# A change to a kernel

A Trainium2 kernel in raw Bass. Each change is traced through the code before it is run; then its result is given, and at the end why.

## The inputs

From the reference program:

~~~python
D_MODEL = 1024
BATCH = 1
SEQ = 256
DEPTH = 2
BRANCH_WIDTH = 512
N_BRANCHES = 3
SWA_Q_HEADS = 8
SWA_KV_HEADS = 2
SWA_GROUP = SWA_Q_HEADS // SWA_KV_HEADS
SWA_HEAD_DIM = BRANCH_WIDTH // SWA_Q_HEADS
WINDOW = 128
N_BUCKETS = 32
MAX_DISTANCE = 128
CONV_CHANNELS = BRANCH_WIDTH
CONV_WIDTH = 31
MLA_HEADS = 8
MLA_Q_RANK = 256
MLA_KV_RANK = 128
MLA_NOPE_DIM = 64
MLA_ROPE_DIM = 32
MLA_V_DIM = BRANCH_WIDTH // MLA_HEADS
ROPE_THETA = 10000.0
Q_BLOCK = 128
D_FF = 4 * D_MODEL
EPS = 1e-6
NEG_INF = -1e30
IN_SPLIT_SIZES = (
    SWA_Q_HEADS * SWA_HEAD_DIM,
    SWA_KV_HEADS * SWA_HEAD_DIM,
    SWA_KV_HEADS * SWA_HEAD_DIM,
    2 * CONV_CHANNELS,
    MLA_Q_RANK,
    MLA_KV_RANK,
    MLA_ROPE_DIM,
    N_BRANCHES * D_MODEL,
)
IN_COLS = sum(IN_SPLIT_SIZES)
IN_SPLIT_POINTS = tuple(sum(IN_SPLIT_SIZES[: i + 1]) for i in range(len(IN_SPLIT_SIZES) - 1))
DEPTH_2 = 1
GRID_W = 64
CTX_LEN = 256
H_RET = 4
RET_DK = 128
RET_DV = 128
RET_W = H_RET * RET_DV
def setup_inputs(seed=0):
    out = dict(first_inputs(seed))
    for name, value in second_inputs(seed + 1).items():
        if name != "x":
            out[name + "_2"] = value
    return out
def setup_inputs(seed=0):
    import zlib
    import numpy as np
    out = dict(_drawn_inputs(seed))
    spreads = {}
    factors = {'swa_sinks': 5.902,
     'g_q_norm': 4.025,
     'g_kv_norm': 3.303,
     'b_conv_ln': 3.579,
     'norm_mix_post_2': 4.203,
     'norm_ffn_post_2': 6.246,
     'gdn_a_log_2': 2.812,
     'ret_gn_w_2': 4.008,
     'gdn_norm_w_2': 4.677}
    for name, (base, spread) in spreads.items():
        noise = np.random.default_rng([zlib.crc32(name.encode()), seed]).standard_normal(out[name].shape)
        drawn = base * np.exp(spread * noise) if base else spread * noise
        out[name] = jnp.asarray(drawn.astype(out[name].dtype))
    for name, factor in factors.items():
        out[name] = (out[name] * factor).astype(out[name].dtype)
    return out
~~~

## The kernel

This version passes the check below. Parts that the changes do not touch are left out, as marked.

~~~python
from contextlib import ExitStack
import numpy as np
import concourse.bass as bass
import concourse.mybir as mybir
ALU = mybir.AluOpType
ACT = mybir.ActivationFunctionType
AX = mybir.AxisListType
F32 = mybir.dt.float32
I32 = mybir.dt.int32
F32R = mybir.dt.float32r
P = 128
D = 1024
T = 256
KT = D // P
# ... lines 15 to 17 left out
HEADS = 8
# ... lines 19 to 27 left out
RH = 4
C = 128
EXPERTS = 64
# ... lines 31 to 81 left out
CP = {}
# ... lines 83 to 92 left out
def tables():
# ... lines 94 to 125 left out
    inv = (np.float32(10000.0) ** (-np.arange(32, dtype=np.float32) / np.float32(32))).astype(np.float32)
# ... lines 127 to 140 left out
def build(nc, stream, experts, params_once, params_layer, consts, positions, ctx_t, x_t, small, wt_rows, out):
    with ExitStack() as ctx:
# ... lines 143 to 146 left out
        ps = ctx.enter_context(nc.psum_tensor("ps", [P, 8, 512], F32))
# ... lines 148 to 152 left out
        xT = sb("xT", [P, KT, T])
# ... lines 154 to 158 left out
        modT = sb("modT", [P, 48, 2])
        def carve(at_, *dims):
            n = int(np.prod(dims))
            v = arena[:, at_:at_ + n]
            if len(dims) == 1:
                return v
            names = "abc"[:len(dims)]
            return v.rearrange(f"p ({' '.join(names)}) -> p {' '.join(names)}", **dict(zip(names, dims)))
# ... lines 167 to 197 left out
        bias = sb("bias", [P, HEADS, 384])
# ... lines 199 to 219 left out
        def T_(name, n=None, start=0):
            return cst[:, CP[name] + start:CP[name] + start + n]
# ... lines 222 to 301 left out
        MOD_FIRST, MIX_FIRST = 4, 6
# ... lines 303 to 323 left out
        def copy_bias_tile(act, i):
            act.wait_ge(s_bf, i + 1)
            nc.scalar.copy(bias_tile(i), ps[:, 2 + i, :]).then_inc(s_bc, 1)
# ... lines 327 to 340 left out
        def load_bias(sp):
            sp.wait_ge(s_bs, 16 * 6 * QG)
            sp.dma_start(bias[:, :, :], bias_rows).then_inc(s_bl, 16)
        c2 = carve(0, CP_COLS - CP_FIRST)
        hT = carve(2820, KT, 2 * T)
# ... lines 346 to 352 left out
        gkT = carve(19244, RH, 2 * T)
        gqT = carve(21292, RH, T)
        gkt = carve(22316, 4, RH, C)
        gvt = carve(24364, 4, RH, C)
# ... lines 357 to 365 left out
        buf = [[carve(12036 + 3072 * d + 512 * n, RH, C) for n in range(6)] for d in range(2)]
        AT, MT, X, XT, U, PT = range(6)
        state = [carve(18180 + 512 * d, RH, C) for d in range(2)]
        r_prev = [[carve(12036 + 512 * (2 * d + s), RH, C) for s in range(2)] for d in range(2)]
        r_ks = [carve(14084, RH, C), hT[:, 4:8, 0:C]]
        r_qs = [carve(14596, RH, T), carve(15620, RH, T)]
        r_dm = carve(16644, RH, C)
# ... lines 373 to 379 stand in the diff
        mo = carve(16132, KT, T)
        oh = carve(18180, 2, RH, C)
        stat3 = carve(8964, 2 * T)
        h2T = carve(2820, KT, T)
# ... lines 384 to 415 left out
        part = [work[0:EXPERTS, 612 + n:613 + n] for n in range(4)]
# ... lines 417 to 428 left out
        def C2(name, n=C, start=0):
            o = CP[name] - CP_FIRST + start
            return c2[:, o:o + n]
        la = sm[:, 0:32].rearrange("p (t c) -> p t c", t=4)
        beta = sm[:, 32:64].rearrange("p (t c) -> p t c", t=4)
# ... lines 434 to 443 left out
        gpost = sm[:, 224:232]
        gffn = sm[:, 232:240]
# ... lines 446 to 449 left out
        be = [sm[:, 328 + 4 * d:332 + 4 * d] for d in range(2)]
        ksc = sm[:, 336:340]
        tmp_b = sm[:, 340:372].rearrange("p (t c) -> p t c", t=4)
        STEPS = [(q, s) for q in range(2) for s in range(2)]
        def tile_of(q, s, d):
            return 2 * q + (s if d == 0 else 1 - s)
        RET_STEPS = [(q, s, d) for q, s in STEPS[:3] for d in range(2)]
        F2 = ["fin", "cnorm", "m0", "xnorm"] + [f"m{i}" for i in range(1, MOD_FIRST)] + ["mt0"] + [f"rk{t}" for t in range(4)] + [f"rv{t}" for t in range(4)]
        F2 += [f"gk{h}" for h in range(4)] + [f"gv{h}" for h in range(4)] + ["gab"]
        F2 += ["rq2", "rq3", "gqA", "gqB", "m4", "m5"] + [f"l2k{h}" for h in range(4)] + ["m6", "m7", "l2qA", "l2qB", "mt1"]
        F2 += ["m8", "m9", "m10", "m11", "mt2", "rkv000", "rkv001", "krT2", "krT3", "rkv010", "rkv011", "qrT2", "qrT3", "rkv100", "rkv101"]
# ... lines 461 to 478 stand in the diff
        full2 = [sem(f"result_full_{b}") for b in range(8)]
        free2 = [sem(f"result_free_{b}") for b in range(8)]
        events = {name: sem(name) for name in (
            "squares", "modulated", "unit_squares", "heads_ready",
# ... lines 483 to 522 left out
        def E_(name):
            return events[name]
        def b2(name):
            return F2_AT[name] % 8
        def bank2(name, *dims):
            v = ps[:, b2(name), :]
            return v if not dims else v.rearrange("p (a b) -> p a b", a=dims[0])
        def room(pe, name):
            if F2_AT[name] >= 8:
                pe.wait_ge(free2[b2(name)], F2_AT[name] // 8)
        def got(eng, name):
            eng.wait_ge(full2[b2(name)], F2_AT[name] // 8 + 1)
        def read(eng, name):
            eng.sem_inc(free2[b2(name)], 1)
        def over(a, shape):
            return a.broadcast_to(shape)
        def heads_col(a, n=C):
            return a.rearrange("p (h o) -> p h o", o=1).broadcast_to([P, a.shape[1], n])
        def heads_row(a, h=RH):
            return a.rearrange("p (o n) -> p o n", o=1).broadcast_to([P, h, a.shape[1]])
        def second_tensor(pe):
# ... lines 544 to 546 left out
            def mul(o, lhs, rhs, start, stop, **kw):
                mm = nc.tensor.matmul(o, lhs, rhs, start=start, stop=stop, **kw)
                if pend and start and not stop:
                    mm.then_inc(used[pend.pop()], 1)
                return mm
            def take():
                c = chunk_at[0]
                chunk_at[0] += 1
                pe.wait_ge(landed[c % SLOTS], 16 * (c // SLOTS + 1))
                return slot_raw[c % SLOTS][:, :]
            def spent():
                assert not pend
                pend.append((chunk_at[0] - 1) % SLOTS)
            def done(mm, name):
                mm.then_inc(full2[b2(name)], 1)
            def stats(name, src, nk, n, o=0):
                room(pe, name)
                for k in range(nk):
                    mm = mul(bank2(name)[:, o:o + n], ones_m, src(k), k == 0, k == nk - 1)
                done(mm, name)
            pe.wait_ge(E_("squares"), 1)
# ... lines 568 to 585 left out
            pe.wait_ge(E_("squares"), 2)
# ... lines 587 to 589 left out
            pe.wait_ge(E_("squares"), 3)
# ... lines 591 to 594 left out
            pe.wait_ge(E_("modulated"), 1)
            for nm in ("rk", "rv"):
                w = take()
                for t in range(4):
                    room(pe, f"{nm}{t}")
                    if nm == "rk" and t == 2:
                        pe.wait_ge(E_("normed"), 2)
# ... lines 602 to 625 left out
            def features(names, w, rhs, nk, o=0):
                for i, name in enumerate(names):
                    room(pe, name)
                    for j in range(2):
                        for k in range(nk):
                            a = o + ((2 * i + j) * nk + k) * P
                            mm = mul(bank2(name, 2)[:, j, :], w[:, a:a + P], rhs(k), k == 0, k == nk - 1)
                    done(mm, name)
            xh = lambda k: hT[:, k, T:2 * T]
            features(["gqA", "gqB"], take(), xh, KT)
            spent()
            def unit_sums(names, src, first):
                for i, name in enumerate(names):
                    pe.wait_ge(E_("unit_squares"), first + i)
# ... lines 640 to 654 left out
                    mm = nc.tensor.transpose(bank2(name)[:, h * P:(h + 1) * P], src(h), T_("ident", P))
# ... lines 656 to 701 left out
            def heads4(name, lhs, rhs, more=None):
                room(pe, name)
                for h in range(4):
                    y = bank2(name)[:, h * P:(h + 1) * P]
                    mm = nc.tensor.matmul(y, lhs(h), rhs(h), start=True, stop=more is None)
# ... lines 707 to 725 stand in the diff
                        pe.wait_ge(E_("level_mask"), 2 * (7 * i + n) + d + 1)
# ... lines 727 to 732 stand in the diff
                        if n < 6:
                            heads4(f"XU{n}_{q}{s}{d}", lambda h: B[XT][:, h, :], lambda h: B[U][:, h, :])
                        heads4(f"UX{n}_{q}{s}{d}", lambda h: B[U][:, h, :], lambda h: B[XT][:, h, :])
                for d in range(2):
                    B = buf[d]
# ... lines 738 to 744 left out
                if q:
# ... lines 746 to 749 left out
                    for d in range(2):
# ... lines 751 to 753 left out
                        heads4(f"o{q}{s}{d}", lambda h: B[PT][:, h, :], lambda h: B[MT][:, h, :],
                               (lambda h: B[AT][:, h, :], lambda h: state[d][:, h, :]))
                for d in range(2):
                    B = buf[d]
# ... lines 758 to 788 stand in the diff
        def experts_tensor(pe):
            mm = nc.tensor.matmul
            ones_m = ones[:, :]
            GU, XG, Y, ACC = 0, 1, 2, 4
            def weights_in(n, k):
                return gu[n % IN_RING][:, :].rearrange("p (m k c) -> p k m c", m=4, k=KT)[:, k]
            def weights_out(n, k, half):
# ... lines 796 to 804 stand in the diff
            for t in range(2):
                for n in range(2):
                    for j in range(4):
                        z = nc.tensor.transpose(ps[:, ACC + 2 * t + n, j * P:(j + 1) * P], h2T[:, 4 * n + j, t * P:(t + 1) * P], T_("ident", P))
# ... lines 809 to 823 left out
            mm(ps[:, 3, 192:256], C2("strict_f"), sel[1], start=False, stop=True).then_inc(E_("tables_full"), 1)
            shared_in(1)
            pe.wait_ge(E_("routing"), 2)
            mm(ps[0:64, 2, 0:2], C2("strict_f")[0:64, 0:64], spare_n[0:64, :], start=True, stop=True).then_inc(E_("tables_full"), 1)
# ... lines 828 to 830 left out
                    z = nc.tensor.transpose(ps[:, t, k * P:(k + 1) * P], hid_shared[t][:, k * P:(k + 1) * P], T_("ident", P))
# ... lines 832 to 851 left out
            nc.tensor.transpose(ps[0:UNITS, 2, 0:P], table[:, 0, :], T_("ident", P)).then_inc(E_("tables_full"), 1)
# ... lines 853 to 890 left out
                    z = nc.tensor.transpose(ps[:, GU, k * P:(k + 1) * P], hid[:, k * P:(k + 1) * P], T_("ident", P))
# ... lines 892 to 936 left out
                    z = nc.tensor.transpose(ps[:, k // 2, (k % 2) * T + t * P:(k % 2) * T + (t + 1) * P], y_norm[:, t, k * P:(k + 1) * P], T_("ident", P))
# ... lines 938 to 941 left out
        def second_scalar(act):
# ... lines 943 to 948 left out
            A(sq2[:, :, 0:T], xT[:, :, :], ACT.Square).then_inc(E_("squares"), 1)
            def copy_mod(i):
# ... lines 951 to 953 left out
                nc.scalar.copy(mod_row(i), bank2(f"m{i}")).then_inc(E_("mod_rows"), 1)
                act.wait_ge(E_("mod_rows"), i + 1)
                read(act, f"m{i}")
            act.wait_ge(E_("mean_squares"), 1)
            A(stat2[:, 0:T], stat2[:, 0:T], ACT.Sqrt).then_inc(E_("roots"), 1)
            act.wait_ge(E_("loads2"), 48)
            A(sq2[:, :, T:2 * T], ctxT, ACT.Square).then_inc(E_("squares"), 1)
            act.wait_ge(E_("x_steps"), 1)
            A(sq2[:, :, 0:T], xT[:, :, :], ACT.Square).then_inc(E_("squares"), 1)
            act.wait_ge(E_("mean_squares"), 2)
            A(stat2[:, T:2 * T], stat2[:, T:2 * T], ACT.Sqrt).then_inc(E_("roots"), 1)
            copy_mod(0)
            act.wait_ge(E_("mean_squares"), 3)
            A(stat2[:, 0:T], stat2[:, 0:T], ACT.Sqrt).then_inc(E_("roots"), 1)
            for i in range(1, MOD_FIRST):
                copy_mod(i)
            act.wait_ge(E_("normed"), 1)
            for k in range(KT):
                z = A(hT[:, k, 0:T], hT[:, k, 0:T], ACT.Identity, bias=modT[:, k, 1:2], scale=gmix[:, 0, k:k + 1])
            z.then_inc(E_("modulated"), 1)
# ... lines 974 to 1008 left out
            for h in range(4):
                act.wait_ge(E_("convs"), h + 1)
                link(A(gkT[:, h, :], gkT[:, h, :], ACT.Silu))
                A(gkt[:, h, :, :].rearrange("p h d -> p (h d)"), gkT[:, h, :], ACT.Square).then_inc(E_("unit_squares"), 1)
# ... lines 1013 to 1018 left out
            for i in range(2):
                act.wait_ge(E_("convs"), 2 * i + 10)
                link(A(gqT[:, 2 * i:2 * i + 2, :], gqT[:, 2 * i:2 * i + 2, :], ACT.Silu))
                A(gvt[:, i, :, :].rearrange("p (a h) d -> p a (h d)", a=2), gqT[:, 2 * i:2 * i + 2, :], ACT.Square).then_inc(E_("unit_squares"), 1)
            copy_mod(6)
            copy_mod(7)
            for h in range(6):
                act.wait_ge(E_("mean_squares"), h + 4)
                A(l2[h], l2[h], ACT.Sqrt).then_inc(E_("roots"), 1)
# ... lines 1028 to 1061 left out
            for t in range(4):
                got(act, f"gvt{t}")
                link(nc.scalar.copy(gvt[:, t, :, :], bank2(f"gvt{t}", 4)))
                read(act, f"gvt{t}")
            act.sem_inc(E_("copied"), 1)
# ... lines 1067 to 1072 stand in the diff
                    B = buf[d]
                    act.wait_ge(E_("last"), 2 * i + d + 1)
                    A(eglast[d], glast[d], ACT.Exp)
                    link(A(etail[d], etail[d], ACT.Exp))
# ... lines 1077 to 1082 stand in the diff
                        link(nc.scalar.copy(buf[d][U], bank2(f"U{n}_{q}{s}{d}", 4)))
                        read(act, f"U{n}_{q}{s}{d}")
                        act.sem_inc(E_("u_copied"), 1)
# ... lines 1086 to 1090 left out
                for d in range(2):
                    got(act, f"v{q}{s}{d}")
                    link(nc.scalar.copy(buf[d][MT], bank2(f"v{q}{s}{d}", 4)))
                    read(act, f"v{q}{s}{d}")
                    act.sem_inc(E_("vnew"), 1)
                if q:
                    for d in range(2):
                        got(act, f"Gq{q}{s}{d}")
# ... lines 1099 to 1134 stand in the diff
            act.wait_ge(E_("tables_full"), 1)
            A(rw[:, 0, :, :], ps[:, 2, 0:P].rearrange("p (t e) -> p t e", t=2), ACT.Exp, scale=-1.0).then_inc(E_("router_exp"), 1)
            for i in range(4):
                act.wait_ge(E_("turned"), i + 1)
                nc.scalar.copy(h2_hi[i // 2][:, 512 * (i % 2):512 * (i % 2) + 512], ps[:, 4 + i, :]).then_inc(E_("h2_rounded"), 1)
            for t in range(2):
# ... lines 1141 to 1143 left out
                A(silu_g, ps[:, t, 0:256], ACT.Silu).then_inc(E_("silu_done"), 1)
            def copy_hidden(dst, bank, n):
                act.wait_ge(E_("hidden_turned"), n)
                nc.scalar.copy(dst, ps[:, bank, 0:256].rearrange("p (k s) -> p k s", k=2)).then_inc(E_("hidden_copied"), 1)
            for t in range(2):
                copy_hidden(hidT[:, t, :, :], t, t + 1)
            def copy_gathered(g, i):
                act.wait_ge(E_("gathered"), 4 * g + i + 1)
                nc.scalar.copy(xg[g % 2][:, 2 * i:2 * i + 2, :], ps[:, 1, :].rearrange("p (k s) -> p k s", k=2)).then_inc(E_("gathered_copied"), 1)
            for i in range(4):
                copy_gathered(0, i)
            for i in range(UNITS):
# ... lines 1156 to 1158 left out
                A(silu_g, ps[:, 0, 0:256], ACT.Silu).then_inc(E_("silu_done"), 1)
# ... lines 1160 to 1164 left out
                for half in range(2):
# ... lines 1166 to 1168 left out
                    nc.scalar.copy(y_hi[:, 512 * half:512 * half + 512], ps[:, 2 + half, :]).then_inc(E_("y_by_scalar"), 1)
# ... lines 1170 to 1174 left out
            z.then_inc(E_("squares"), 1)
            act.wait_ge(E_("mean_squares"), 14)
            A(y_scale, y_scale, ACT.Sqrt).then_inc(E_("roots"), 1)
            act.wait_ge(E_("roots"), 14)
            for half in range(2):
                A(y_norm[:, 0, 512 * half:512 * half + 512], ps[:, 4 + half, :], ACT.Identity, scale=y_scale[:, 0:1]).then_inc(E_("y_by_scalar"), 1)
# ... lines 1181 to 1183 left out
        def sync_tail(sp):
# ... lines 1185 to 1197 left out
            for half in range(2):
                sp.wait_ge(E_("x_out"), half + 1)
                sp.dma_start(out[:, 4 * half:4 * half + 4, :], xT[:, 4 * half:4 * half + 4, :]).then_inc(s_out, 16)
# ... lines 1201 to 1216 left out
        def second_vector(dve):
            link = Step(dve, E_("vector_step_2"))
            tt, ts, stt = nc.vector.tensor_tensor, nc.vector.tensor_scalar, nc.vector.scalar_tensor_tensor
            cp, red = nc.vector.tensor_copy, nc.vector.tensor_reduce
            def inv(a, src, n):
                link(ts(a, src, 1.0 / n, EPS, ALU.mult, ALU.add))
# ... lines 1223 to 1225 left out
            nc.vector.reciprocal(stat2[:, 0:T], stat2[:, 0:T]).then_inc(E_("mean_squares"), 1)
            dve.wait_ge(E_("roots"), 1)
# ... lines 1228 to 1230 left out
            dve.sem_inc(E_("x_steps"), 1)
# ... lines 1232 to 1242 left out
            for name, o, n in (("cnorm", T, 2), ("xnorm", 0, 3)):
# ... lines 1244 to 1247 left out
                nc.vector.reciprocal(st, st).then_inc(E_("mean_squares"), 1)
                dve.wait_ge(E_("roots"), n)
# ... lines 1250 to 1254 left out
            dve.sem_inc(E_("normed"), 1)
            for k in range(KT):
                z = ts(hT[:, k, T:2 * T], hT[:, k, T:2 * T], gmix[:, 1, k:k + 1], modT[:, k, 0:1], ALU.mult, ALU.add)
            z.then_inc(E_("normed"), 1)
# ... lines 1259 to 1305 left out
            def scale_keys(n):
# ... lines 1307 to 1310 left out
                tt(r_ks[n % 2], kr[:, tile_of(q, s, d), :, :], heads_col(kdec[:, 4 * d:4 * d + 4]), ALU.mult).then_inc(E_("ret_keys_scaled"), 1)
            units = [f"l2k{h}" for h in range(4)] + ["l2qA", "l2qB"]
            for h, name in enumerate(units):
# ... lines 1314 to 1316 left out
                nc.vector.reciprocal(l2[h], l2[h]).then_inc(E_("mean_squares"), 1)
# ... lines 1318 to 1320 left out
            for h in range(6):
                dve.wait_ge(E_("roots"), h + 4)
# ... lines 1323 to 1382 left out
                z = nc.vector.memset(state[d], 0.0)
            link(z)
            for i, (q, s) in enumerate(STEPS):
# ... lines 1386 to 1395 stand in the diff
                    e = slice(4 * d, 4 * d + 4)
                    g = f"{q}{s}{d}"
                    B = buf[d]
                    tri = heads_row(C2("tri_f" if d == 0 else "tri_b"))
                    got(dve, "Gr" + g)
                    Gr = bank2("Gr" + g, 4)
# ... lines 1402 to 1404 left out
                    link(tt(B[PT], Gr, heads_col(gcol[:, t, e]), ALU.subtract))
                    read(dve, "Gr" + g)
                    dve.sem_inc(E_("last"), 1)
                    link(tt(B[PT], B[PT], tri, ALU.mult))
                    dve.sem_inc(E_("relative"), 1)
# ... lines 1410 to 1434 stand in the diff
                        g = f"{n}_{q}{s}{d}"
                        if n == 0:
                            got(dve, "U" + g)
                            link(tt(B[X], heads_row(T_("ident", P)), bank2("U" + g, 4), ALU.subtract))
                            read(dve, "U" + g)
                            dve.sem_inc(E_("inverse"), 1)
                        if n < 6:
                            lev = "level_f" if d == 0 else "level_b"
# ... lines 1443 to 1451 stand in the diff
                            read(dve, "XU" + g)
# ... lines 1453 to 1467 stand in the diff
                    link(tt(buf[d][X], gkt[:, t, :, :], heads_col(etail[d]), ALU.mult))
                    dve.sem_inc(E_("tail"), 1)
# ... lines 1470 to 1496 left out
            for n, o in enumerate((o_ret, o_gdn)):
# ... lines 1498 to 1507 left out
                nc.vector.reciprocal(r8, r8).then_inc(E_("mean_squares"), 1)
                dve.wait_ge(E_("roots"), n + 10)
                link(tt(o3, o3, col(r8), ALU.mult))
                dve.sem_inc(E_("heads_normed"), 1)
            dve.wait_ge(E_("gates_ready_2"), 1)
            for nm, dst, g, z_ in (("ryT", ryT, "ret_gn", rgT), ("gyT", gyT, "gdn_norm", gzT)):
                for t in range(2):
# ... lines 1515 to 1518 left out
                    read(dve, f"{nm}{t}")
                dve.sem_inc(E_("branch_inputs"), 1)
            dve.wait_ge(E_("gates_ready_2"), 2)
# ... lines 1522 to 1557 stand in the diff
            link(nc.vector.reciprocal(sc, sc))
            rb = vec[:, VP["router_bias"]:VP["router_bias"] + 64].rearrange("p (o e) -> p o e", o=1).broadcast_to([P, 2, 64])
            link(tt(bi, sc, rb, ALU.add))
# ... lines 1561 to 1583 left out
            for i in range(4):
                dve.wait_ge(E_("h2_rounded"), i + 1)
                o = slice(512 * (i % 2), 512 * (i % 2) + 512)
                tt(h2_lo[i // 2][:, o], ps[:, 4 + i, :], h2_hi[i // 2][:, o].bitcast(F32), ALU.subtract).then_inc(E_("h2_rest"), 1)
# ... lines 1588 to 1620 left out
            def hidden(dst, src, bank, weight, n):
# ... lines 1622 to 1624 left out
                else:
                    stt(dst, src, weight, ps[:, bank, 256:512], ALU.mult, ALU.mult).then_inc(E_("expert_hidden_ready"), 1)
# ... lines 1627 to 1672 left out
            spread = lambda a, n: a.rearrange("p (j o) -> p j o", o=1).broadcast_to([P, 16, n])
# ... lines 1674 to 1684 left out
            cp(token_of[0:UNITS, :], ps[0:UNITS, 2, 0:P]).then_inc(E_("routing"), 1)
# ... lines 1686 to 1691 left out
            for i in range(UNITS):
# ... lines 1693 to 1697 left out
                    dve.wait_ge(E_("combined"), i - 1)
                ts(give[i % 2][:, :], token_row, table[:, 0, q:q + 1], None, ALU.is_equal).then_inc(E_("gives_ready"), 1)
                for half in range(2):
# ... lines 1701 to 1707 stand in the diff
            nc.vector.reciprocal(y_scale, y_scale).then_inc(E_("mean_squares"), 1)
            dve.wait_ge(E_("roots"), 14)
            for half in range(2):
# ... lines 1711 to 1718 left out
        def _(sp):
            sp.dma_start(xT[:, :, :], x_t).then_inc(s_x, 16)
# ... lines 1721 to 1736 left out
        def _(pe):
# ... lines 1738 to 1741 left out
            def mul(o, lhs, rhs, start, stop):
                mm = nc.tensor.matmul(o, lhs, rhs, start=start, stop=stop)
                if pending and start and not stop:
                    mm.then_inc(used[pending.pop()], 1)
                return mm
            def spent(chunk):
                assert not pending
                pending.append(chunk % SLOTS)
            pe.wait_ge(s_ones, 1)
            for l in range(LAYERS):
# ... lines 1752 to 1756 left out
                def done(mm, name, chunk=None):
                    mm.then_inc(full[bank_of(name)], 1)
# ... lines 1759 to 1843 left out
                        mm = nc.tensor.transpose(ps[:, T_BANK + n % 2, s * P:(s + 1) * P], probs[:, n % 3, s * P:(s + 1) * P], T_("ident", P))
# ... lines 1845 to 1966 left out
        def gate_conv(act, l):
            act.wait_ge(s_cv, at(l, 1, 1))
            act.wait_ge(s_cl, at(l, 2, 1))
            nc.scalar.activation(upad[:, :, 0:T], conv[:, :, :], ACT.Square).then_inc(s_cc, 1)
        def gate_conv_var(act, l):
            act.wait_ge(s_var, at(l, 4, 3))
            nc.scalar.activation(stat[:, 0, :], stat[:, 0, :], ACT.Sqrt).then_inc(s_std, 1)
# ... lines 1974 to 1978 left out
        def _(act):
            link = Step(act, a_chain)
            for l in range(LAYERS):
# ... lines 1982 to 1985 left out
                nc.scalar.activation(sq[:, :, :], xT[:, :, :], ACT.Square).then_inc(s_sq, 1)
                act.wait_ge(s_var, at(l, 4, 1))
                nc.scalar.activation(stat[:, 0, :], stat[:, 0, :], ACT.Sqrt).then_inc(s_std, 1)
                if l == 0:
                    act.wait_ge(s_load, 16 * 4)
                    nc.scalar.activation(csil[:, :, 0], vec[:, VP["c"]:VP["c"] + 8], ACT.Exp, scale=-1.0)
                    nc.scalar.activation(csil[:, :, 1], vec[:, VP["c_ctx"]:VP["c_ctx"] + 8], ACT.Exp, scale=-1.0).then_inc(s_sil, 1)
                for i in range(2):
                    wait_full(act, f"q{i}", l)
                    nc.scalar.copy(qT[:, 2 * i:2 * i + 2, :], pair(f"q{i}")).then_inc(free[bank_of(f"q{i}")], 1)
                wait_full(act, "kv", l)
                nc.scalar.copy(kv[:, :, :], pair("kv")).then_inc(free[bank_of("kv")], 1)
# ... lines 1998 to 2001 left out
                nc.scalar.activation(csq[:, 0:2, :], pair("cq"), ACT.Square).then_inc(s_cq, 1)
# ... lines 2003 to 2019 left out
                if l == 0:
                    act.wait_ge(s_ang, 1)
                    nc.scalar.activation(rope_cs[64:96, 0, :], turns[64:96, 0, :], ACT.Sin)
                    nc.scalar.activation(rope_cs[64:96, 1, :], turns[64:96, 1, :], ACT.Sin,
                                         scale=cst[64:96, CP["rope_sign"]:CP["rope_sign"] + 1]).then_inc(s_sin, 1)
# ... lines 2025 to 2048 left out
                def exps(n):
                    act.wait_ge(s_nm, at(l, 16, n + 1))
                    for t, (a, e) in enumerate(SEG):
                        mm = nc.scalar.activation(probs[:, n % 3, a:e], probs[:, n % 3, a:e], ACT.Exp,
                                                  bias=nmax[:, n % 3, t:t + 1], accum_out=esum[:, n % 3, t:t + 1])
# ... lines 2054 to 2108 left out
        def _(dve):
            link = Step(dve, v_chain)
            tt, ts, stt = nc.vector.tensor_tensor, nc.vector.tensor_scalar, nc.vector.scalar_tensor_tensor
# ... lines 2112 to 2172 left out
            for l in range(LAYERS):
# ... lines 2174 to 2247 left out
                def soften(n):
# ... lines 2249 to 2256 left out
                    scale = 64 ** -0.5 if n < 8 else 96 ** -0.5
# ... lines 2258 to 2362 left out
def _features(w, first, count, width=P):
# ... lines 2364 to 2380 left out
def _mix_stream(w_in, w_ret, w_gdn, w_o):
    r = np.arange
    S = 2064
# ... lines 2384 to 2446 left out
    got = r.results[0]["out_0"]
    return np.ascontiguousarray(got.transpose(2, 1, 0).reshape(1, T, D))
~~~

## The check

Each version is built for the chip and then run in the instruction-level simulator with its race detector on. The run must end, and the outputs must be finite and agree with the reference within bounds. A version can fail by a data race, a semaphore race, a deadlock, NaN or inf, wrong values, a read of memory that it has not written, or a refusal by the build. The simulator fills memory that was never written with NaN and refuses most reads of bytes that still belong to an earlier tile.

## Change 1, to the kernel above

~~~diff
--- before.py
+++ after.py
@@ -373,7 +373,15 @@
         r_tmp = hT[:, 0:4, 0:C]
         rgT = carve(6916, 4, T)
         gzT = carve(7940, 4, T)
-        gates2 = carve(22316, 16, T)
+        gates_early = carve(9988, 4, T)
+        gates_late = carve(22316, 12, T)
+        sq_post = carve(22316, KT, T)
+        def gates2(a, n):
+            return gates_early[:, a:a + n, :] if a < 4 else gates_late[:, a - 4:a - 4 + n, :]
+        EARLY = [("rg", n) for n in range(4)] + [("gz", n) for n in range(4)] + [("ga", n) for n in range(4)]
+        def early_home(n):
+            nm, k = EARLY[n]
+            return {"rg": rgT, "gz": gzT, "ga": gates_early}[nm][:, k, :]
         ryT = carve(12036, 4, T)
         gyT = carve(13060, 4, T)
         merged2 = carve(14084, KT, T)
@@ -461,18 +469,24 @@
         F2 += [f"gkt{t}" for t in range(4)] + [f"gvt{t}" for t in range(4)] + ["gcol", "oret2", "oret3"]
         for q, s in STEPS:
             for d in range(2):
-                g = f"{q}{s}{d}"
-                F2 += ["Gr" + g, "Br" + g, "KK" + g] + (["KQ" + g] if q else [])
+                F2 += [f"Gr{q}{s}{d}"]
+            for d in range(2):
+                F2 += [f"KK{q}{s}{d}", f"Br{q}{s}{d}"]
+            if q:
+                F2 += [f"KQ{q}{s}{d}" for d in range(2)]
+            i = STEPS.index((q, s))
+            F2 += [f"early{3 * i}"]
             for n in range(7):
                 F2 += [f"U{n}_{q}{s}{d}" for d in range(2)]
+                if n == 0:
+                    F2 += [f"early{3 * i + 1}"]
                 for d in range(2):
                     F2 += ([f"XU{n}_{q}{s}{d}"] if 0 < n < 6 else []) + ([f"UX{n}_{q}{s}{d}"] if n else [])
             F2 += [f"w{q}{s}{d}" for d in range(2)] + [f"v{q}{s}{d}" for d in range(2)]
             if q:
                 F2 += [f"Gq{q}{s}{d}" for d in range(2)] + [f"o{q}{s}{d}" for d in range(2)]
-            F2 += [f"S{q}{s}{d}" for d in range(2)]
-        F2 += [f"rg{i}" for i in range(2)] + [f"gz{i}" for i in range(2)] + [f"ga{i}" for i in range(8)]
-        F2 += ["ryT0", "ryT1", "gyT0", "gyT1"]
+            F2 += [f"S{q}{s}{d}" for d in range(2)] + [f"early{3 * i + 2}"]
+        F2 += [f"ga{i}" for i in range(2, 6)] + ["ryT0", "ryT1", "gyT0", "gyT1", "ga6", "ga7"]
         F2 += [f"wr{i}" for i in range(4)] + [f"wg{i}" for i in range(4)] + [f"wo{i}" for i in range(4)] + ["mnorm", "fnorm"]
         F2_AT = {name: n for n, name in enumerate(F2)}
         assert len(F2_AT) == len(F2)
@@ -707,19 +721,35 @@
                     if more is not None:
                         mm = nc.tensor.matmul(y, more[0](h), more[1](h), start=False, stop=True)
                 done(mm, name)
+            xh = lambda k: hT[:, k, T:2 * T]
+            early_chunk = [None]
+            def early(n):
+                if n % 4 == 0:
+                    early_chunk[0] = take()
+                name = f"early{n}"
+                room(pe, name)
+                for k in range(KT):
+                    a = ((n % 4) * KT + k) * P
+                    mm = mul(bank2(name)[:, 0:T], early_chunk[0][:, a:a + P], xh(k), k == 0, k == KT - 1)
+                done(mm, name)
+                if n % 4 == 3:
+                    spent()
             for i, (q, s) in enumerate(STEPS):
+                def keys(d):
+                    t = tile_of(q, s, d)
+                    return lambda h: gkT[:, h, t * P:(t + 1) * P]
                 for d in range(2):
-                    t = tile_of(q, s, d)
-                    g = f"{q}{s}{d}"
-                    B = buf[d]
-                    pe.wait_ge(E_("spread"), 4 * i + 2 * d + 1)
-                    heads4("Gr" + g, lambda h: B[U][:, h, :], lambda h: C2("tri_f" if d == 0 else "tri_b"))
-                    pe.wait_ge(E_("spread"), 4 * i + 2 * d + 2)
-                    heads4("Br" + g, lambda h: B[X][:, h, :], lambda h: T_("ident", P))
-                    kt = lambda h: gkT[:, h, t * P:(t + 1) * P]
-                    heads4("KK" + g, kt, kt)
-                    if q:
-                        heads4("KQ" + g, kt, lambda h: gqT[:, h, (t - 2) * P:(t - 1) * P])
+                    pe.wait_ge(E_("spread"), 4 * i + d + 1)
+                    heads4(f"Gr{q}{s}{d}", lambda h: buf[d][U][:, h, :], lambda h: C2("tri_f" if d == 0 else "tri_b"))
+                for d in range(2):
+                    heads4(f"KK{q}{s}{d}", keys(d), keys(d))
+                    pe.wait_ge(E_("spread"), 4 * i + d + 3)
+                    heads4(f"Br{q}{s}{d}", lambda h: buf[d][X][:, h, :], lambda h: T_("ident", P))
+                if q:
+                    for d in range(2):
+                        t = tile_of(q, s, d)
+                        heads4(f"KQ{q}{s}{d}", keys(d), lambda h: gqT[:, h, (t - 2) * P:(t - 1) * P])
+                early(3 * i)
                 for n in range(7):
                     for d in range(2):
                         B = buf[d]
@@ -727,6 +757,8 @@
                         if n:
                             pe.wait_ge(E_("inverse"), 2 * (6 * i + n - 1) + d + 1)
                         heads4(f"U{n}_{q}{s}{d}", lambda h: B[MT][:, h, :], lambda h: B[X][:, h, :] if n else T_("ident", P))
+                    if n == 0:
+                        early(3 * i + 1)
                     for d in range(2) if n else ():
                         B = buf[d]
                         pe.wait_ge(E_("u_copied"), 2 * (6 * i + n - 1) + d + 1)
@@ -758,31 +790,35 @@
                     pe.wait_ge(E_("vnew"), 2 * i + d + 1)
                     pe.wait_ge(E_("tail"), 2 * i + d + 1)
                     heads4(f"S{q}{s}{d}", lambda h: B[X][:, h, :], lambda h: B[MT][:, h, :])
-            features(["rg0", "rg1"], take(), xh, KT)
-            spent()
-            features(["gz0", "gz1"], take(), xh, KT)
-            spent()
-            for i in range(4):
+                early(3 * i + 2)
+            for i in range(1, 3):
                 features([f"ga{2 * i}", f"ga{2 * i + 1}"], take(), xh, KT)
                 spent()
             for nm, src in (("ryT", o_ret), ("gyT", o_gdn)):
                 pe.wait_ge(E_("heads_normed"), 1 if nm == "ryT" else 2)
                 for t in range(2):
                     turned(f"{nm}{t}", lambda h: src[:, t, h, :])
+            features(["ga6", "ga7"], take(), xh, KT)
+            spent()
             pe.wait_ge(E_("branch_inputs"), 1)
             features([f"wr{i}" for i in range(4)], take(), lambda k: ryT[:, k, :], 4)
             spent()
             pe.wait_ge(E_("branch_inputs"), 2)
             features([f"wg{i}" for i in range(4)], take(), lambda k: gyT[:, k, :], 4)
             spent()
-            pe.wait_ge(E_("merged2"), 1)
+            def merged_part(k):
+                pe.wait_ge(E_("merged2"), k // 2 + 1)
+                return merged2[:, k, :]
+            def squares_part(first):
+                def part(k):
+                    pe.wait_ge(E_("squares"), first + k // 2)
+                    return sq_post[:, k, :]
+                return part
             for i in range(2):
-                features([f"wo{2 * i}", f"wo{2 * i + 1}"], take(), lambda k: merged2[:, k, :], KT)
+                features([f"wo{2 * i}", f"wo{2 * i + 1}"], take(), merged_part, KT)
                 spent()
-            pe.wait_ge(E_("squares"), 4)
-            stats("mnorm", lambda k: gates2[:, k, :], KT, T)
-            pe.wait_ge(E_("squares"), 5)
-            stats("fnorm", lambda k: gates2[:, k, :], KT, T)
+            stats("mnorm", squares_part(4), KT, T)
+            stats("fnorm", squares_part(8), KT, T)
             for b in range(8):
                 pe.wait_ge(free2[b], (len(F2) - b + 7) // 8)
             experts_tensor(pe)
@@ -796,9 +832,9 @@
                 return dn[n % OUT_RING][:, :].rearrange("p (m k c) -> p k m c", m=8, k=2)[:, k, 4 * half:4 * half + 4]
             def wide(b, rows=slice(0, P)):
                 return ps[rows, b, :].rearrange("p (m c) -> p m c", m=4)
-            pe.wait_ge(E_("modulated"), 2)
             for t in range(2):
                 for k in range(KT):
+                    pe.wait_ge(E_("modulated"), 2 + k // 2)
                     z = mm(ps[:, 2, 64 * t:64 * t + 64], h2T[:, k, t * P:(t + 1) * P],
                            w_small[:, 128 + 64 * k:192 + 64 * k], start=(k == 0), stop=(k == KT - 1))
             z.then_inc(E_("tables_full"), 1)
@@ -1067,6 +1103,10 @@
             act.wait_ge(E_("decay_ready"), 3)
             link(A(egcol, gcol, ACT.Exp))
             act.sem_inc(E_("decay_exps"), 1)
+            def copy_early(n):
+                got(act, f"early{n}")
+                link(nc.scalar.copy(early_home(n), bank2(f"early{n}")[:, 0:T]))
+                read(act, f"early{n}")
             for i, (q, s) in enumerate(STEPS):
                 for d in range(2):
                     g = f"{q}{s}{d}"
@@ -1077,6 +1117,8 @@
                     act.wait_ge(E_("relative"), 2 * i + d + 1)
                     link(A(B[PT], B[PT], ACT.Exp))
                     act.sem_inc(E_("decays"), 1)
+                copy_early(3 * i)
+                copy_early(3 * i + 1)
                 for n in range(1, 7):
                     for d in range(2):
                         got(act, f"U{n}_{q}{s}{d}")
@@ -1099,36 +1141,38 @@
                         link(A(buf[d][AT], bank2(f"Gq{q}{s}{d}", 4), ACT.Exp))
                         read(act, f"Gq{q}{s}{d}")
                         act.sem_inc(E_("gq_exp"), 1)
-            for i in range(2):
-                got(act, f"rg{i}")
-                link(A(rgT[:, 2 * i:2 * i + 2, :], bank2(f"rg{i}", 2), ACT.Silu))
-                read(act, f"rg{i}")
-            for i in range(2):
-                got(act, f"gz{i}")
-                link(A(gzT[:, 2 * i:2 * i + 2, :], bank2(f"gz{i}", 2), ACT.Silu))
-                read(act, f"gz{i}")
-            act.sem_inc(E_("gates_ready_2"), 1)
-            for i in range(8):
+                copy_early(3 * i + 2)
+            link(A(gates_early, gates_early, ACT.Tanh, scale=0.5))
+            for i in range(2, 4):
                 got(act, f"ga{i}")
-                link(A(gates2[:, 2 * i:2 * i + 2, :], bank2(f"ga{i}", 2), ACT.Tanh, scale=0.5))
+                link(A(gates2(2 * i, 2), bank2(f"ga{i}", 2), ACT.Tanh, scale=0.5))
                 read(act, f"ga{i}")
-            act.sem_inc(E_("gates_ready_2"), 1)
             for n in range(2):
                 act.wait_ge(E_("mean_squares"), n + 10)
                 A(r8, r8, ACT.Sqrt).then_inc(E_("roots"), 1)
-            act.wait_ge(E_("x_steps"), 2)
-            A(gates2[:, 0:8, :], mo, ACT.Square).then_inc(E_("squares"), 1)
+            link(A(rgT, rgT, ACT.Silu))
+            link(A(gzT, gzT, ACT.Silu))
+            act.sem_inc(E_("gates_ready_2"), 1)
+            for i in range(4, 8):
+                got(act, f"ga{i}")
+                link(A(gates2(2 * i, 2), bank2(f"ga{i}", 2), ACT.Tanh, scale=0.5))
+                read(act, f"ga{i}")
+            act.sem_inc(E_("gates_ready_2"), 1)
+            for i in range(4):
+                got(act, f"wo{i}")
+                A(sq_post[:, 2 * i:2 * i + 2, :], bank2(f"wo{i}", 2), ACT.Square, scale=0.5).then_inc(E_("squares"), 1)
             act.wait_ge(E_("mean_squares"), 12)
             A(stat3[:, 0:T], stat3[:, 0:T], ACT.Sqrt).then_inc(E_("roots"), 1)
-            act.wait_ge(E_("x_steps"), 3)
-            A(gates2[:, 0:8, :], xT[:, :, :], ACT.Square).then_inc(E_("squares"), 1)
+            for i in range(4):
+                act.wait_ge(E_("x_steps"), i + 2)
+                A(sq_post[:, 2 * i:2 * i + 2, :], xT[:, 2 * i:2 * i + 2, :], ACT.Square).then_inc(E_("squares"), 1)
             act.wait_ge(E_("mean_squares"), 13)
-            A(stat3[:, 0:T], stat3[:, 0:T], ACT.Sqrt).then_inc(E_("roots"), 1)
-            act.wait_ge(E_("normed"), 3)
-            for k in range(KT):
-                z = A(h2T[:, k, :], h2T[:, k, :], ACT.Identity, bias=modT[:, 24 + k, 0:1], scale=gffn[:, k:k + 1])
-            link(z)
-            act.sem_inc(E_("modulated"), 1)
+            A(stat3[:, T:2 * T], stat3[:, T:2 * T], ACT.Sqrt).then_inc(E_("roots"), 1)
+            for i in range(4):
+                act.wait_ge(E_("normed"), i + 3)
+                for k in (2 * i, 2 * i + 1):
+                    z = A(h2T[:, k, :], h2T[:, k, :], ACT.Identity, bias=modT[:, 24 + k, 0:1], scale=gffn[:, k:k + 1])
+                z.then_inc(E_("modulated"), 1)
             experts_scalar(act, link)
         def experts_scalar(act, link):
             A = nc.scalar.activation
@@ -1386,10 +1430,11 @@
                 for d in range(2):
                     t = tile_of(q, s, d)
                     e = slice(4 * d, 4 * d + 4)
-                    link(cp(buf[d][U], heads_col(la[:, t, e])))
-                    dve.sem_inc(E_("spread"), 1)
-                    link(cp(buf[d][X], heads_col(beta[:, t, e])))
-                    dve.sem_inc(E_("spread"), 1)
+                    cp(buf[d][U], heads_col(la[:, t, e])).then_inc(E_("spread"), 1)
+                for d in range(2):
+                    t = tile_of(q, s, d)
+                    e = slice(4 * d, 4 * d + 4)
+                    cp(buf[d][X], heads_col(beta[:, t, e])).then_inc(E_("spread"), 1)
                     tt(be[d], beta[:, t, e], egcol[:, t, e], ALU.mult)
                 for d in range(2):
                     t = tile_of(q, s, d)
@@ -1410,25 +1455,21 @@
                 for d in range(2):
                     g = f"{q}{s}{d}"
                     B = buf[d]
-                    tri = heads_row(C2("tri_f" if d == 0 else "tri_b"))
                     strict = heads_row(C2("strict_f" if d == 0 else "strict_b"))
-                    dve.wait_ge(E_("decays"), 2 * i + d + 1)
-                    link(tt(B[PT], B[PT], tri, ALU.mult))
-                    link(tt(B[AT], B[PT], strict, ALU.mult))
                     got(dve, "KK" + g)
-                    link(tt(B[AT], B[AT], bank2("KK" + g, 4), ALU.mult))
+                    link(tt(B[AT], bank2("KK" + g, 4), strict, ALU.mult))
                     read(dve, "KK" + g)
                     got(dve, "Br" + g)
                     link(tt(B[AT], B[AT], bank2("Br" + g, 4), ALU.mult))
                     read(dve, "Br" + g)
+                    dve.wait_ge(E_("decays"), 2 * i + d + 1)
+                    link(tt(B[AT], B[AT], B[PT], ALU.mult))
                     lev = "level_f" if d == 0 else "level_b"
                     link(tt(B[MT], B[AT], heads_row(C2(lev)), ALU.mult))
                     dve.sem_inc(E_("level_mask"), 1)
-                    link(tt(B[XT], heads_row(T_("ident", P)), B[MT], ALU.subtract))
-                    if q:
-                        got(dve, "KQ" + g)
-                        link(tt(B[PT], B[PT], bank2("KQ" + g, 4), ALU.mult))
-                        read(dve, "KQ" + g)
+                for d in range(2):
+                    B = buf[d]
+                    tt(B[XT], heads_row(T_("ident", P)), B[MT], ALU.subtract)
                 for n in range(7):
                     for d in range(2):
                         B = buf[d]
@@ -1443,9 +1484,21 @@
                             got(dve, "U" + g)
                             link(tt(B[MT], B[AT], heads_row(C2(lev, C, C * (n + 1))), ALU.mult))
                             dve.sem_inc(E_("level_mask"), 1)
+                    if q and n == 0:
+                        for d in range(2):
+                            B = buf[d]
+                            link(tt(B[PT], B[PT], heads_row(C2("tri_f" if d == 0 else "tri_b")), ALU.mult))
+                            got(dve, f"KQ{q}{s}{d}")
+                            link(tt(B[PT], B[PT], bank2(f"KQ{q}{s}{d}", 4), ALU.mult))
+                            read(dve, f"KQ{q}{s}{d}")
                     for d in range(2) if n else ():
                         B = buf[d]
                         g = f"{n}_{q}{s}{d}"
+                        if n == 6:
+                            t = tile_of(q, s, d)
+                            tt(B[AT], gvt[:, t, :, :], heads_col(beta[:, t, 4 * d:4 * d + 4]), ALU.mult)
+                            got(dve, "U" + g)
+                            tt(B[X], gkt[:, t, :, :], heads_col(be[d]), ALU.mult)
                         if n < 6:
                             got(dve, "XU" + g)
                             link(tt(B[X], B[X], bank2("XU" + g, 4), ALU.subtract))
@@ -1453,15 +1506,7 @@
                         got(dve, "UX" + g)
                         link(tt(B[XT], B[XT], bank2("UX" + g, 4), ALU.subtract))
                         read(dve, "UX" + g)
-                        if n < 6:
-                            dve.sem_inc(E_("inverse"), 1)
-                for d in range(2):
-                    t = tile_of(q, s, d)
-                    e = slice(4 * d, 4 * d + 4)
-                    B = buf[d]
-                    tt(B[AT], gvt[:, t, :, :], heads_col(beta[:, t, e]), ALU.mult)
-                    link(tt(B[X], gkt[:, t, :, :], heads_col(be[d]), ALU.mult))
-                    dve.sem_inc(E_("rhs"), 1)
+                        dve.sem_inc(E_("inverse" if n < 6 else "rhs"), 1)
                 for d in range(2):
                     t = tile_of(q, s, d)
                     got(dve, f"w{q}{s}{d}")
@@ -1522,36 +1567,37 @@
             for n, nm in enumerate(("wr", "wg")):
                 for i in range(4):
                     name = f"{nm}{i}"
-                    g = gates2[:, 8 * n + 2 * i:8 * n + 2 * i + 2, :]
+                    g = gates2(8 * n + 2 * i, 2)
                     m = merged2[:, 2 * i:2 * i + 2, :]
                     got(dve, name)
                     link(stt(m if n == 0 else g, g, 1.0, bank2(name, 2), ALU.add, ALU.mult))
                     read(dve, name)
                     if n:
-                        link(tt(m, m, g, ALU.add))
-            dve.sem_inc(E_("merged2"), 1)
+                        tt(m, m, g, ALU.add).then_inc(E_("merged2"), 1)
             for i in range(4):
                 got(dve, f"wo{i}")
-                link(ts(mo[:, 2 * i:2 * i + 2, :], bank2(f"wo{i}", 2), 0.5, None, ALU.mult))
+                for k in range(2):
+                    z = ts(mo[:, 2 * i + k, :], bank2(f"wo{i}", 2)[:, k, :], 0.5, gpost[:, 2 * i + k:2 * i + k + 1], ALU.mult, ALU.mult)
+                link(z)
+                dve.wait_ge(E_("squares"), i + 4)
                 read(dve, f"wo{i}")
-            dve.sem_inc(E_("x_steps"), 1)
             got(dve, "mnorm")
             inv(stat3[:, 0:T], bank2("mnorm")[:, 0:T], D)
             read(dve, "mnorm")
             nc.vector.reciprocal(stat3[:, 0:T], stat3[:, 0:T]).then_inc(E_("mean_squares"), 1)
             dve.wait_ge(E_("roots"), 12)
-            link(tt(mo, mo, heads_row(stat3[:, 0:T], KT), ALU.mult))
-            for k in range(KT):
-                z = stt(xT[:, k, :], mo[:, k, :], gpost[:, k:k + 1], xT[:, k, :], ALU.mult, ALU.add)
-            link(z)
-            dve.sem_inc(E_("x_steps"), 1)
+            for i in range(4):
+                pair2 = slice(2 * i, 2 * i + 2)
+                link(tt(mo[:, pair2, :], mo[:, pair2, :], heads_row(stat3[:, 0:T], 2), ALU.mult))
+                tt(xT[:, pair2, :], xT[:, pair2, :], mo[:, pair2, :], ALU.add).then_inc(E_("x_steps"), 1)
             got(dve, "fnorm")
-            inv(stat3[:, 0:T], bank2("fnorm")[:, 0:T], D)
+            inv(stat3[:, T:2 * T], bank2("fnorm")[:, 0:T], D)
             read(dve, "fnorm")
-            nc.vector.reciprocal(stat3[:, 0:T], stat3[:, 0:T]).then_inc(E_("mean_squares"), 1)
+            nc.vector.reciprocal(stat3[:, T:2 * T], stat3[:, T:2 * T]).then_inc(E_("mean_squares"), 1)
             dve.wait_ge(E_("roots"), 13)
-            link(tt(h2T, xT[:, :, :], heads_row(stat3[:, 0:T], KT), ALU.mult))
-            dve.sem_inc(E_("normed"), 1)
+            for i in range(4):
+                pair2 = slice(2 * i, 2 * i + 2)
+                tt(h2T[:, pair2, :], xT[:, pair2, :], heads_row(stat3[:, T:2 * T], 2), ALU.mult).then_inc(E_("normed"), 1)
             dve.wait_ge(E_("router_exp"), 1)
             sc, bi, wt = rw[:, 0, :, :], rw[:, 1, :, :], rw[:, 2, :, :]
             link(ts(sc, sc, 1.0, None, ALU.add))
@@ -1701,7 +1747,7 @@
                     dve.wait_ge(E_("y_by_scalar"), 2 * i + half + 1)
                     o = slice(512 * half, 512 * half + 512)
                     tt(y_lo[:, o], ps[:, 2 + half, :], y_hi[:, o].bitcast(F32), ALU.subtract).then_inc(E_("y_by_vector"), 1)
-            dve.wait_ge(E_("squares"), 6)
+            dve.wait_ge(E_("squares"), 12)
             sums = y_sum.rearrange("p (t n) -> p t n", t=2)
             link(tt(y_scale, sums[:, :, 0], sums[:, :, 1], ALU.add))
             link(ts(y_scale, y_scale, 1.0 / D, EPS, ALU.mult, ALU.add))
~~~

### Trace

1. Hunks in order.
 - Carves: `gates2` is split into `gates_early` (9988..11012) and `gates_late` (22316..25388). `sq_post` is 22316..24364. `EARLY` homes are `rgT`, `gzT`, `gates_early`.
 - `F2`: Gr, KK/Br, KQ are regrouped, and twelve `early` banks are woven into the scan. `ga6`, `ga7` follow `gyT1`.
 - PE: `early(n)`, new `spread` counts, `merged_part`, `squares_part`, `modulated` waits per pair.
 - ACT: `copy_early`, later Silu/Tanh, squares taken from the `wo` banks, pairwise squares and modulation.
 - DVE: `spread` via then_inc, mask order, KQ moved, n == 6 builds the right-hand sides, pairwise tail. The last `squares` wait is 12.

2. PE order against `F2`. For q=1 the list is Gr0, Gr1, KK0, Br0, KK1, Br1, KQ0, KQ1, early, U0_0, U0_1, early+1, U1_0, U1_1, XU1_0. The code issues the same sequence: `heads4` for KK, then the `spread` wait, then Br. After S comes `early(3 * i + 2)`. Then come ga2..ga5, ryT, gyT, ga6, ga7, wr. Names and order agree.

3. Can the 8-bank ring block? For q=1, early sits on Gr0's bank, early+1 on Br0's, U1_0 on KK1's, XU1_0 on KQ0's. DVE frees the first three before its second `level_mask`, and KQ0 under `if q and n == 0`, which needs only U0. For q=0 at i=1, early reuses the previous S1 bank and U0_0 reuses early(3i-1), which ACT frees after its `v` copies; at i=0 the two reuse the `oret2` and `oret3` banks. ACT waits for early+1 behind U0. U0 waits for `level_mask`, which needs `decays`, and ACT posts that before `copy_early(3 * i)`. No cycle appears.

4. Weight chunks. `early` takes at n=0, 4, 8 and indexes `((n % 4) * KT + k) * P`. The old `features` used `((2*i + j)*nk + k)*P` over four blocks, the same layout. The chunk order stays rg, gz, ga 0-3, 4-7, 8-11, 12-15. `spent()` at n=3, 7, 11 leaves one pending entry, popped by the next `mul` with start and not stop. `heads4` calls `nc.tensor.matmul` directly and never pops. The assert holds.

5. `spread`: per step DVE posts U0, U1, X0, X1 as 4i+1..4i+4. PE waits 4i+d+1 for Gr and 4i+d+3 for Br. At i=3, d=1 these are 14 and 16. Dropping `link` loses no DVE read-after-write, since `la` and `beta` are the sources and U, X are read by PE only behind those counts.

6. Mask algebra. AT is now KK*strict, *Br, *PT, with PT not yet masked. Outside the triangle PT is exp(0)=1, since the difference was multiplied by `tri` before Exp. The strict zeros therefore stay zero and nothing overflows. For q=1 PT is multiplied by `tri` before KQ. Beyond AT, PT feeds only `o`, issued under `if q`. Values agree.

7. Is XT ready for PE after the unlinked `tt(B[XT], ...)`? Its MT source was linked. The next linked DVE instruction, on X at n=0, is followed by `inverse`. DVE is strict FIFO per the Trainium skill's PSUM page. The old unlinked AT write before a linked X write and `rhs` used the same covering, and the chain semaphore on a later instruction stands behind each count here.

8. n == 6: AT is overwritten before `got U6`. Its last use in the inverse was the n=5 level mask, linked, and PE's U, XU, UX read MT, X, XT, U only. X is overwritten after `got(dve, "U" + g)`, which covers U6's read of X, and no XU6 exists. `rhs` is posted after the linked XT subtraction, two per step. The `inverse` count stays at 12 per pair of steps.

9. Memory of the new homes. `gates_late` replaces gkt and part of gvt. ACT writes it on `got ga2`, issued by PE after the S matmuls that waited `tail`, so DVE's gkt and gvt reads are done. `sq_post` covers ga channels 4..11. The `wo0` bank needs `merged2` ≥ 4, hence all gate reads have finished. The x half of `hT` is outside `r_ks` and `r_tmp` (columns 0:C). Lines 346-352 and 357-365, which hold the tenants of 6916..8964 and 9988..11012, are left out, so what else lives there during the scan cannot be read. The first 2048 words are plainly meant to be free after the retention phase.

10. Counts. `squares`: 1, 2, 3, then wo 4..7, x 8..11, experts 12. PE waits 4 + k//2 and 8 + k//2, and DVE's final wait is 12. `x_steps` is 1 then 2..5, and ACT waits i+2. `normed` is 2 then 3..6, with waits i+3. `modulated` is 1 then 2..5, with PE waits 2 + k//2. `mean_squares` and `roots` stay at 10..14. `gates_ready_2` has two posts. The first comes after the r8 roots that `heads_normed` needs and depends on neither ga4 nor ryT, so the exchange closes.

11. Gate values. The early tiles are raw copies. Tanh with scale 0.5 runs in place on `gates_early`, and Silu on rgT and gzT, each before its `gates_ready_2` post. `gates2(4, 2)` is late[0:2], and `gates2(14, 2)` is late[10:12], the last pair.

12. Tail arithmetic. ACT squares 0.5*wo, without `gpost`. DVE stores 0.5*wo*gpost, then multiplies by the root and adds xT. The old order multiplied by `gpost` last, so the product is equal. `ts` takes an immediate and a [P, 1] pointer, both legal. `stat3[:, T:2 * T]` is inside its carve. Reuse of `sq_post` for xT waits on `x_steps`, which follows `got mnorm`, so PE's mnorm reads are over.

13. The `wo` banks: ACT does `got(act, f"wo{i}")` then Square, and DVE does `got(dve, f"wo{i}")` then two `ts`. Does anything order the two? No. DVE waits `squares` i+4 only after its own reads, before `read`. Both are reads, so no byte is changed under a reader, and the bank is released only after both finish. The Trainium skill's PSUM page warns that on silicon even ACT-read with DVE-read of one bank and quadrant raises PSUM_COLLISION. So this is a real hardware hazard. The skill does not say whether the simulator's detector counts two unordered reads as a conflict.

14. Weighing. Slots, counts, layouts and algebra close. The riskiest new access is the paired read of a `wo` bank. Its release is closed by `dve.wait_ge(E_("squares"), i + 4)`, but the two reads remain unordered. Behind it come the unseen tenants near 9988. No wrong value, deadlock or write-involved race was found, so passing is more likely. If it fails, a bank conflict on `wo0` would come first.

Verdict before the run: it passes the check (chance of passing: 60 in 100).

### Result

The version failed with a data race.

~~~text
PsumBankConflict: PSUM bank conflict (core 0): Activation READ(ps) and the earlier DVE READ(ps) both use PSUM bank 4, partitions 0-31, and nothing orders them: the earlier instruction is DVE instruction #1370 and engine Activation is only synchronized with DVE instructions through #1368.
Prior Instruction I-18531 : DVE TensorScalarPtr out=[dt.float32@mem_set+32772:[[44544, 128], [1, 256]]] in=[dt.float32@ps_set+2304:[[4096, 128], [1, 256]], 0.5, dt.float32@mem_set+43661:[[44544, 128], [1, 1]]] op0=AluOpType.mult reverse0=False op1=AluOpType.mult reverse1=False apply_transpose=False is_tensor_scalar_addr=False is_scalar_tensor_tensor=False is_tensor_tensor_scan=False negate_second_output=False  update:S[vector_step_2]++1
Current Instruction I-14899 : ACT Activation wait:S[result_full_4]>=38 out=[dt.float32@mem_set+38700:[[44544, 128], [1, 512]]] in=[dt.float32@ps_set+2048:[[4096, 128], [1, 512]], 0, 0.5, 0] func=ActivationFunctionType.Square  update:S[squares]++1
~~~

## Trying a fix

Step 13 found this: ACT's Square (I-14899, `result_full_4` >= 38, a `wo` bank) and DVE's `ts` (#1370) both read bank 4, ACT having synchronized only through #1368. DVE's existing `squares` wait must precede its reads; the other three banks gain the same order.

~~~diff
--- before.py
+++ after.py
@@ -1577,8 +1577,8 @@
             for i in range(4):
                 got(dve, f"wo{i}")
+                dve.wait_ge(E_("squares"), i + 4)
                 for k in range(2):
                     z = ts(mo[:, 2 * i + k, :], bank2(f"wo{i}", 2)[:, k, :], 0.5, gpost[:, 2 * i + k:2 * i + k + 1], ALU.mult, ALU.mult)
                 link(z)
-                dve.wait_ge(E_("squares"), i + 4)
                 read(dve, f"wo{i}")
             got(dve, "mnorm")
~~~

Each Square posts `squares` i+4 on completion, so DVE now reads the bank only afterwards, and `read` still follows both. ACT's four Squares need only full `wo` banks, not `mo` or `x_steps`, so no cycle arises, and no count changes. The remaining risk is a fault hidden behind this one, such as an unseen tenant near 9988 or in the pairwise tail; the earlier scan has likely run clean. Chance of passing: 85 in 100.

The patched version passed the check.

The run confirms that making DVE wait for `squares` before its two reads removes the reported conflict, and that no deadlock or hidden fault shows in the simulator; the patched version was not run on a chip. The patch cures the fault for the four `wo` banks with an existing count. It gives up only the overlap of the two engines' reads within one bank, which the rule forbids, and keeps the change. The forecast's risk near 9988 rested on left-out lines. A pass does not prove each hunk alone.

## Why change 1 failed

The message and the Trainium skill's PSUM page agree on the rule: two engines on one bank and quadrant conflict, reads against reads included. Before the change ScalarE squared `mo`, in SBUF, after `x_steps`, so only VectorE read the `wo` banks. By that page ScalarE-read with VectorE-read raised `PSUM_COLLISION` on 20 of 20 executes, and readers mostly got wrong data. This kernel on a chip: not run.

The trace in hindsight. Step 13 found the exact pair but left open whether the detector counts two unordered reads. The result shows that the check counts a PSUM bank conflict as a data race, so the unordered pair was enough to fail. Step 14 rightly named a conflict on `wo0` as the first to come, yet judged passing more likely because no write was involved; that verdict was the error.

Step 8 also miscounts: `inverse` rises by two for each n from 0 to 5, so 12 per step, as `2 * (6 * i + n - 1) + d + 1` needs, not 12 per pair of steps.

Step 7's finding on the unlinked `XT` write stands. The patched version keeps that write and passed.

To carry over. When a change lets ScalarE and VectorE both read the same quadrant of one PSUM bank, check that something orders the two reads, such as a wait before the second engine's read; a wait placed only before the bank's release does not order them, and on trn2 two such reads at the same time collide.
